# A change to a kernel

A Trainium2 kernel in raw Bass. Each change is traced through the code before it is run; then its result is given, and at the end why.

## The inputs

From the reference program:

~~~python
D_MODEL = 2048
BATCH = 1
SEQ = 256
DEPTH = 1
DEC_BATCH = 8
DEC_SEQ = 1
PAST_LEN = 2048
PAGE_SIZE = 128
EPS = 1e-6
MIX_WIDTH = D_MODEL
GLA_WIDTH = MIX_WIDTH // 2
GDN_WIDTH = MIX_WIDTH - GLA_WIDTH
GLA_HEADS = 4
GLA_DV = GLA_WIDTH // GLA_HEADS
GLA_DK = GLA_DV // 2
GLA_KW = GLA_HEADS * GLA_DK
GLA_GATE_RANK = 16
GLA_GATE_TEMP = 16.0
GDN_HEADS = 8
GDN_DV = GDN_WIDTH // GDN_HEADS
GDN_DK = GDN_DV
GDN_KW = GDN_HEADS * GDN_DK
GDN_VW = GDN_HEADS * GDN_DV
GDN_CONV_DIM = 2 * GDN_KW + GDN_VW
CONV_W = 4
CHUNK = 64
N_MEM = 256
XA_HEADS = 4
XA_HD = D_MODEL // XA_HEADS
D_FF = ((8 * D_MODEL + 767) // 768) * 256
IN_SIZES = (GLA_KW, GLA_KW, GLA_WIDTH, GLA_WIDTH, GLA_GATE_RANK, GDN_CONV_DIM, GDN_VW, GDN_HEADS, GDN_HEADS)
IN_COLS = sum(IN_SIZES)
kernel_name = "hybrid_gla_gdn_memory_decoder"
~~~

The reference program's inputs, by name, type and shape:

~~~text
x_prompt: float32 [1, 256, 2048]
x_sample: float32 [8, 1, 2048]
mem_prompt: float32 [1, 256, 2048]
cache_mem_k: float32 [1, 8, 256, 4, 512]
cache_mem_v: float32 [1, 8, 256, 4, 512]
state_gla: float32 [1, 8, 4, 128, 256]
state_gdn: float32 [1, 8, 8, 128, 128]
state_conv: float32 [1, 8, 3, 3072]
g_mix: float32 [1, 2048]
w_in: float32 [1, 2048, 7200]
gla_w_gate2: float32 [1, 16, 512]
gla_b_gate: float32 [1, 512]
gla_g_out: float32 [1, 256]
gdn_conv_w: float32 [1, 4, 3072]
gdn_a_log: float32 [1, 8]
gdn_dt_bias: float32 [1, 8]
gdn_g_out: float32 [1, 128]
w_out: float32 [1, 2048, 2048]
g_xattn: float32 [1, 2048]
g_mem: float32 [1, 2048]
xa_w_q: float32 [1, 2048, 2048]
xa_w_k: float32 [1, 2048, 2048]
xa_w_v: float32 [1, 2048, 2048]
xa_w_o: float32 [1, 2048, 2048]
g_ffn: float32 [1, 2048]
ffn_w_gate: float32 [1, 2048, 5632]
ffn_w_up: float32 [1, 2048, 5632]
ffn_w_down: float32 [1, 5632, 2048]
g_final: float32 [2048]
~~~

## The kernel

This version passes the check below. Parts that the changes do not touch are left out, as marked.

~~~python
from contextlib import ExitStack
import concourse.bass as bass
from concourse import mybir
F32 = mybir.dt.float32
R32 = mybir.dt.float32r
U32 = mybir.dt.uint32
ACT = mybir.ActivationFunctionType
ALU = mybir.AluOpType
AX_X = mybir.AxisListType.X
ds = bass.ds
P = 128
D = 2048
KT = D // P
T = 256
NB = 8
# ... lines 16 to 83 left out
def build(nc, a, o):
# ... lines 85 to 87 left out
    with ExitStack() as ctx:
# ... lines 89 to 93 left out
        def place(name, shape, dt, at=None):
            n = 4
            for d in shape[1:]:
                n *= d
            if at is None:
                at = Here.at
                Here.at += (n + 31) // 32 * 32
            return nc.alloc_sbuf_tensor_at(name, shape, dt, offset=at)
# ... lines 102 to 107 left out
        LEVELS0 = Here.at
# ... lines 109 to 123 left out
        w_hi = [place(f"w_hi{b}", [P, KT, P], R32) for b in range(2)]
        w_lo = [place(f"w_lo{b}", [P, KT, P], R32) for b in range(2)]
        A0 = Here.at
        act_hi = place("act_hi", [P, KT, TT], R32)
        act_lo = place("act_lo", [P, KT, TT], R32)
        M0 = Here.at
        cv = place("cv", [P, CT, TT], F32)
        gla = place("gla", [P, 32, TT], F32)
        S0 = Here.at
        strip = place("strip", [P, TT], F32)
        tail = place("tail", [P, 11, CT], F32)
        PRE0 = Here.at
        pre = place("pre", [P, 2, CW - 1 + TT], F32)
        G0 = Here.at
        cst = place("cst", [P, CT, 3 * NB], F32)
        cacc = place("cacc", [P, 2, TT], F32)
        B0 = Here.at
        xrows = place("xrows", [P, NC, D], F32, M0)
        xsrow = place("xsrow", [NB, D], F32, M0 + 16384)
        gmix = place("gmix", [KT, P], F32, M0 + 24576)
        grows = place("grows", [87 - KT, P], F32, M0 + 40960)
        cwrows = place("cwrows", [CW * CT, P], F32, M0 + 41472)
        crows = place("crows", [3 * NB, CT * P], F32, M0 + 28672)
        xsq = place("xsq", [P, 4, TT], F32, M0 + 43008)
        UNIT = 16 * P * 4
        gE = [place(f"gE{b}", [P, GH, T], F32, X0 + 4096 + 4096 * b) for b in range(2)]
        gst = place("gst", [P, NB, GH, GDV], F32, C0 + UNIT)
        A1 = C0 + UNIT + 32768
        gq = [place(f"gq{b}", [P, GH, T], F32, B0 + 8192 * b) for b in range(2)]
        gk = [place(f"gk{b}", [P, GH, T], F32, B0 + 8192 * b + 4096) for b in range(2)]
        gb = place("gb", [P, GH, T], F32, X0)
        gsc = place("gsc", [P, GH * NC, P], F32, X0 + 12288)
        gkd = place("gkd", [P, GH, T], F32, B0)
        gkdt = place("gkdt", [P, GH * NC, P], F32, B0 + 8192)
        gqd = place("gqd", [P, GH, P], F32, B0 + 4096)
        gs1 = place("gs1", [P, GH, GDV], F32, B0)
        gsf = place("gsf", [P, GH, GDV], F32, B0 + 12288)
        gz = place("gz", [P, GH, TT], F32, X0 + 4096)
        gaz = place("gaz", [P, GH, TT], F32, X0 + 8320)
        w2 = place("w2", [RANK, GH * GDK], F32, X0 + 12544)
        tails = place("tails", [4 * CT, 3, P], F32, PRE0)
        gvt = place("gvt", [P, NC, GH * GDV], F32, X0 + 4096)
        gvrow = place("gvrow", [NB, GH * GDV], F32, A1)
        ges = place("ges", [P, GH, NB], F32, CONVW0)
        gqe = place("gqe", [P, GH * NB, GH * NB], F32, C0)
        grow = place("grow", [P, GDV], F32, C0 + 4096)
        gkq = place("gkq", [P, GH, NB], F32, G0 + 256)
        gks = place("gks", [P, GH, NB], F32, CONVW0 + 128)
        gel = place("gel", [P, GH, 1], F32, G0 + 512)
        got = place("got", [P, 8, NB], F32, G0 + 544)
        U = place("U", [P, 16, P], F32, C0 + 2 * UNIT)
        LtD = place("LtD", [P, 16, 64], F32, C0)
        T64 = place("T64", [P, 16, 64], F32, C0)
        Tp = place("Tp", [P, 16, BLOCK], F32, C0 + 6144)
        Yd = place("Yd", [P, 16, 64], F32, C0 + 3 * UNIT)
        Z64 = place("Z64", [P, 16, 64], F32, C0 + 3 * UNIT)
        Yp = place("Yp", [P, 16, BLOCK], F32, C0 + 3 * UNIT + 4096)
        Up = place("Up", [P, 16, BLOCK], F32, C0 + 3 * UNIT + 6144)
        low = place("low", [P, P], F32, LEVELS0)
        packed = place("packed", [P, 6, BLOCK], F32, LEVELS0 + 6 * 4 * P)
        strip_of = place("strip_of", [P, 4], F32, LEVELS0 + 6 * 4 * P + 6 * 4 * BLOCK)
        parity = place("parity", [P, 2], F32, LEVELS0 + 6 * 4 * P + 6 * 4 * BLOCK + 32)
        Lt = place("Lt", [P, 16, P], F32, C0 + 4 * UNIT)
        QK = place("QK", [P, 16, P], F32, C0 + 5 * UNIT)
        ktok = place("ktok", [P, 16, P], F32, C0 + 6 * UNIT)
        vb = place("vb", [P, 16, P], F32, C0 + 7 * UNIT)
        rlen = place("rlen", [P, 16, TT], F32, B0 - 8 * TT)
        bst = place("bst", [P, NB, HB, P], F32, RAW0)
        EG = place("EG", [P, HB, P], F32, B0)
        kbg = place("kbg", [P, HB, P], F32, B0 + 4096)
        nw = place("nw", [P, HB, P], F32, B0 + 8192)
        bs1 = place("bs1", [P, HB, P], F32, B0 + 12288)
        uu = place("uu", [P, 16, P], F32, S0)
        bsf = place("bsf", [P, HB, P], F32, B0)
        urow = place("urow", [HB * NB, P], F32, B0 + 4096)
        sbc = place("sbc", [P, 320], F32, C0 + UNIT + 5120)
        sdiag = place("sdiag", [NB, 2, NB, HB], F32, C0 + 8 * UNIT)
        skq = place("skq", [P, NB, HB], F32, C0 + 8 * UNIT + 512)
        su = place("su", [P, NB, HB], F32, C0 + 8 * UNIT)
        gdk0 = place("gdk0", [P, 2, NB * HB], F32, C0 + 8 * UNIT + 256)
# ... lines 204 to 210 stand in the diff
        TILE = 4 * TT
        oa_hi = place("oa_hi", [P, KT // 2, TT], R32, M0 + 32 * TILE)
        oa_lo = place("oa_lo", [P, KT // 2, TT], R32, M0 + 24 * TILE)
        ob_hi = place("ob_hi", [P, KT // 2, TT], R32, M0 + 8 * TILE)
        ob_lo = place("ob_lo", [P, KT // 2, TT], R32, M0 + 16 * TILE)
        ow_hi = place("ow_hi", [P, KT, TT], R32, M0)
        ow_lo = place("ow_lo", [P, KT, TT], R32, M0 + 4 * KT * TT)
        Q0 = M0 + 8 * KT * TT
        q = place("q", [P, KT, TT], F32, Q0)
        kT = place("kT", [P, KT, NM], F32, Q0 + 4 * KT * TT)
        vm = place("vm", [P, 2, D], F32, Q0 + 4 * KT * (TT + NM))
        mrows = place("mrows", [P, 2, D], F32, Q0 + 4 * KT * (TT + NM))
        R1 = Q0 + 4 * KT * (TT + NM) + 8 * D
        pick_row = place("pick_row", [P, NB], R32, R1)
        q_hi = place("q_hi", [P, XH, 4, 2, NB], R32, SSQ0)
        q_both = place("q_both", [P, XH, 4, 2, NB], F32, SSQ0)
        q_rows = place("q_rows", [P, 2, XD], R32, LEVELS0)
        mt = [kT[:, 14 + b, :].rearrange("p (c d) -> p c d", c=2) for b in range(2)]
        early = [kT[:, 4 * b:4 * b + 4, :].rearrange("p (m k) n -> p m (k n)", m=2) for b in range(EARLY)]
        ring = [place(f"ring{b}", [P, 2, XD], F32, A0 + 4096 * b) for b in range(RING)]
        pr = place("pr", [P, XH, KT // XH * TT], F32, Q0)
        prT = place("prT", [P, XH, KT // XH * NM], F32, Q0 + 4 * KT * TT)
        sc_s = sq[:, 0, 0:2 * NB * XH].rearrange("p (m n) -> p m n", m=2)
        p_s = sq[0:NB * XH, 1, 0:NM]
        spread = place("spread", [P, 2, XH, NB * NB], F32, LEVELS0)
        orow = place("orow", [P, XD], F32, Q0 + 4 * KT * TT + 4 * (KT // XH * NM - XD))
        ff_hi = place("ff_hi", [P, HALF_K, TT], R32, M0)
        ff_lo = place("ff_lo", [P, HALF_K, TT], R32, M0 + 4 * HALF_K * TT)
        F0 = M0 + 8 * HALF_K * TT
        g_s = place("g_s", [P, 2, TT], F32, F0)
        u_s = place("u_s", [P, 2, TT], F32, F0 + 8 * TT)
        f_s = place("f_s", [P, 2, TT], F32, F0 + 16 * TT)
        yT = place("yT", [P, 4, TT], F32, A0)
        yrows = place("yrows", [P, NC, D], F32, F0 + 24 * TT)
        ysrow = place("ysrow", [NB, D], F32, A0 + 17408)
        piece = place("piece", [P, 1024], F32, F0 + 24 * TT + 8 * D)
        piece_row = place("piece_row", [P, 1024], F32, F0 + 24 * TT + 8 * D + 4096)
        x_keep = nc.dram_tensor("x_keep", [P, KT * TT], F32, kind="Internal").ap()
        new_rows = nc.dram_tensor("new_rows", [2 * NB, 1024], F32, kind="Internal").ap()
        ps = ctx.enter_context(nc.psum_tensor("ps", [P, 8, 512], F32))
        W4 = 4
        raw_landed = [[sem(f"raw_landed{b}{m}") for m in range(2)] for b in range(2)]
        hi_split = sem("hi_split")
        lo_split = sem("lo_split")
        units_done = sem("units_done")
        acc_free = sem("acc_free")
        rows_landed = sem("rows_landed")
        crows_landed = sem("crows_landed")
        xrows_landed = sem("xrows_landed")
        mrows_landed = sem("mrows_landed")
        second_half_landed = sem("second_half_landed")
        gmix_landed = sem("gmix_landed")
        consts_ready = sem("consts_ready")
        cols_turned = sem("cols_turned")
        cols_ready = sem("cols_ready")
        x_turned = sem("x_turned")
        x_ready = sem("x_ready")
        x_split = sem("x_split")
        pool_order = sem("pool_order")
        sq_ready = sem("sq_ready")
        ssq_zero = sem("ssq_zero")
        m_taken = sem("m_taken")
        x_taken = sem("x_taken")
        kv_out = sem("kv_out")
        scalars_landed = sem("scalars_landed")
        tails_out = sem("tails_out")
        ff_split = sem("ff_split")
        dve_credit = sem("dve_credit")
        ring_landed = [sem(f"ring_landed{b}") for b in range(RING)]
        q_halved = sem("q_halved")
        q_turned = sem("q_turned")
        q_kept = sem("q_kept")
        k_turned = sem("k_turned")
        mt_ready = sem("mt_ready")
        columns_ready = sem("columns_ready")
        gla_done = sem("gla_done")
        srow_done = sem("srow_done")
        gla_gated = sem("gla_gated")
        o_gated = sem("o_gated")
        o_hi = sem("o_hi")
        sx_copied = sem("sx_copied")
        rows_copied = sem("rows_copied")
# ... lines 293 to 487 left out
        for name in ("turned scalars prep gla_pre gla_exp gla_lvl gla_scored gla_picked gla_turned "
# ... lines 489 to 491 left out
                     "gdn_kbg gdn_f gdn_e gdn_out half_hi half_lo half_done o_mixed bst_landed gdn_sx gdn_sbc gdn_sval "
                     "gdn_ub gdn_u norm_sq norm_sum norm_rb silu_g o_ready tails_copied "
# ... lines 494 to 497 left out
        def W(eng, name, n):
            eng.wait_ge(N[name], n)
# ... lines 500 to 597 left out
        def _(sp):
# ... lines 599 to 642 left out
            sp.wait_ge(srow_done, 1)
# ... lines 644 to 828 left out
        def _(pe):
# ... lines 830 to 1009 left out
            def on_state(step):
                m = step // 4
                for h in (2 * (step % 4), 2 * (step % 4) + 1):
                    for j in range(NB // 2):
                        mm = pe.matmul(ps[32 * j:32 * j + 32, 1, 0:P], sqk[:, 2 * j + m, 32 * h:32 * h + 32],
                                       bst[:, 2 * j + m, h, :], start=m == 0 and h == 0, stop=m == 1 and h == HB - 1)
                if step == NB - 1:
                    mm.then_inc(srow_done, 1)
            def norm_sum(t):
                pe.matmul(ps[:, NORM_BANK[t], 0:TT], ones[:, :], nsq[:, 2 * t, :], start=True, stop=False)
                pe.matmul(ps[:, NORM_BANK[t], 0:TT], ones[:, :], nsq[:, 2 * t + 1, :], start=False, stop=True)\
                  .then_inc(N["norm_sum"], 1)
# ... lines 1022 to 1038 left out
            pe.wait_ge(rows_copied, 1)
            for e in range(2):
                mm = turn(ps[:, 5, 256 + e * P:256 + (e + 1) * P], grow[:, e * P:(e + 1) * P])
            mm.then_inc(N["gla_turned"], 1)
            def sample_rows():
                pe.wait_ge(rows_copied, 2)
                turn(ps[:, 1, 192:320], srow[:, :])
                W(pe, "gdn_sx", 1)
                for m in range(2):
                    pe.matmul(ps[:, 1, m * 64:(m + 1) * 64], ones[0:NB, :],
                              sdiag[:, m, :, :].rearrange("p b h -> p (b h)"), start=True, stop=True)
                pe.matmul(ps[:, 1, 2 * 64:3 * 64], ones[:, :], skq[:, :, :].rearrange("p b h -> p (b h)"),
                          start=True, stop=True).then_inc(N["gdn_sbc"], 1)
            def first_product(half):
                for i in range(4):
                    at = block_of(i)
                    mm = pe.matmul(ps[at, HALF_BANK[half], 0:8 * BLOCK], ident[at, at], Lt[at, 8 * half:8 * half + 8, at],
                                   start=True, stop=True)
                mm.then_inc(N["tyuy_done"], 1)
            def left_product(l, half):
                W(pe, "inv_ready", ready(l - 1, half))
                if l == 2:
                    W(pe, "y_copied", picked(1, half))
                for n in range(8):
                    v = 8 * half + n
                    for p in range(2):
                        at = rows_of(p)
                        mm = pe.matmul(ps[at, HALF_BANK[half], n * BLOCK:(n + 1) * BLOCK], LtD[at, v, :], Tp[at, v, :],
                                       start=True, stop=True)
                mm.then_inc(N["y_done"], 1)
            def right_product(l, half):
                W(pe, "y_copied", picked(l, half))
                for n in range(8):
                    v = 8 * half + n
                    for p in range(2):
                        at = rows_of(p)
                        mm = pe.matmul(ps[at, HALF_BANK[half], n * BLOCK:(n + 1) * BLOCK], Yd[at, v, :], Up[at, v, :],
                                       start=True, stop=True)
                mm.then_inc(N["tyuy_done"], 1)
            def left_of_blocks(half):
                W(pe, "inv_ready", ready(SQUARE_LEVELS, half))
                for n in range(8):
                    v = 8 * half + n
                    for i in (0, 2):
                        mm = pe.matmul(block_ps(i + 1, half, n), Lt[block_of(i), v, block_of(i + 1)], Tp[block_of(i), v, :],
                                       start=True, stop=True)
                mm.then_inc(N["y_done"], 1)
            def right_of_blocks(half):
                W(pe, "y_copied", picked(SQUARE_LEVELS + 1, half))
                for n in range(8):
                    v = 8 * half + n
                    pe.matmul(block_ps(1, half, n), Up[block_of(1), v, :], Yp[block_of(1), v, :], start=True, stop=True)
                    for i in (0, 2):
                        mm = pe.matmul(block_ps(i, half, n), Yp[block_of(i + 1), v, :], Up[block_of(i + 1), v, :],
                                       start=True, stop=True)
                mm.then_inc(N["tyuy_done"], 1)
            def left_of_halves(half):
                W(pe, "inv_ready", ready(SQUARE_LEVELS + 1, half))
                W(pe, "u_spread", 3 * half + 2)
                for n in range(8):
                    v = 8 * half + n
                    mm = pe.matmul(ps[64:P, HALF_BANK[half], 64 * n:64 * n + 64], Lt[0:64, v, 64:P], T64[0:64, v, :],
                                   start=True, stop=True)
                mm.then_inc(N["y_done"], 1)
            def right_of_halves(half):
                W(pe, "y_copied", picked(LEVELS - 1, half))
                W(pe, "u_spread", 3 * half + 3)
                for n in range(8):
                    v = 8 * half + n
                    mm = pe.matmul(ps[0:64, HALF_BANK[half], 64 * n:64 * n + 64], Z64[64:P, v, :], U[64:P, v, 64:P],
                                   start=True, stop=True)
                mm.then_inc(N["tyuy_done"], 1)
            def first_outputs(g):
                W(pe, "inv_ready", ready(LEVELS - 1, g))
                for n in range(4):
                    h = 4 * g + n
                    pe.matmul(unit_ps(g, n), kbg[:, h, :], U[:, 2 * h + 1, :], start=True, stop=True)
                    mm = pe.matmul(unit_ps(2 + g, n), U[:, 2 * h, :], vb[:, 2 * h, :], start=True, stop=True)
                mm.then_inc(N["gdn_f"], 1)
            W(pe, "gdn_lt", 1)
# ... lines 1119 to 1131 stand in the diff
            norm_sum(1)
            left_product(2, 0)
            norm_sum(2)
# ... lines 1135 to 1161 stand in the diff
                W(pe, "gdn_kbg", 2 + g)
                for n in range(4):
                    h = 4 * g + n
                    pe.matmul(unit_ps(4 + g, n), ktok[:, 2 * h, :], uu[:, 2 * h, :], start=True, stop=True)
                    mm = pe.matmul(unit_ps(6 + g, n), uu[:, 2 * h, :], QK[:, 2 * h, :], start=True, stop=True)
                mm.then_inc(N["gdn_f"], 1)
            for g in range(2):
                W(pe, "gdn_e", g + 3)
                for n in range(4):
                    h = 4 * g + n
                    pe.matmul(unit_ps(g, n), U[:, 2 * h + 1, :], vb[:, 2 * h + 1, :], start=True, stop=False)
                    mm = pe.matmul(unit_ps(g, n), nw[:, h, :], bs1[:, h, :], start=False, stop=True)
                mm.then_inc(N["gdn_f"], 1)
            W(pe, "gdn_sval", 1)
            turn(ps[0:NB * HB, 2, 0:P], su[:, :, :].rearrange("p b h -> p (b h)")).then_inc(N["gdn_u"], 1)
            for g in range(2):
                W(pe, "gdn_e", g + 5)
                for n in range(4):
                    h = 4 * g + n
                    pe.matmul(unit_ps(4 + g, n), bs1[:, h, :], cv[:, h, P:T], start=True, stop=False)
                    pe.matmul(unit_ps(4 + g, n), uu[:, 2 * h + 1, :], QK[:, 2 * h + 1, :], start=False, stop=True)
                    mm = pe.matmul(unit_ps(6 + g, n), ktok[:, 2 * h + 1, :], uu[:, 2 * h + 1, :], start=True, stop=True)
                mm.then_inc(N["gdn_f"], 1)
            def head_sums(g):
                ph = PH["w_out"]
                W(pe, "norm_sq", g + 2)
                banks = (acc(ph, 2), acc(ph, 3)) if g == 0 else (4, 5)
                for t in range(4):
                    mm = pe.matmul(ps[:, banks[t // 2], (t % 2) * T:(t % 2 + 1) * T], ones[:, :], osq[:, 4 * g + t, 0:T],
                                   start=True, stop=True)
                if g == 1:
                    mm = pe.matmul(ps[:, 6, 0:64], ones[:, :], osq[:, :, T:TT], start=True, stop=True)
                mm.then_inc(N["norm_sum"], 1)
            W(pe, "o_ready", 2)
            W(pe, "gdn_ub", 1)
            head_sums(0)
            half_products(pe, 0, 0, 0, 4)
            head_sums(1)
            half_products(pe, 0, 0, 4, 8)
            W(pe, "norm_rb", GH + 1 + 1)
            half_products(pe, 2, 0)
            half_products(pe, 1, 0)
            half_products(pe, 3, 0)
            W(pe, "o_ready", 4)
            for u in range(4):
                half_products(pe, u, 1)
            with pe.Fori(1, PH["w_out"].loops) as i:
                for u in range(4):
                    out_products(pe, i, u)
            pe.wait_ge(acc_free, PH["x_q"].t0 + ACC_CREDIT)
            def first_even(h):
                p = KEYS_AT[QUERY_AT[h]][0] if h else 0
                return p + p % 2
            def turn_query(h):
                pe.wait_ge(q_halved, h + 1 + 1)
                if h:
                    W(pe, "s_dot", first_even(h) - 2 + 1 + 2)
                for d in range(4):
                    mm = turn(ps[0:2 * NB, 6, d * P:(d + 1) * P], q_both[:, h, d, :, :].rearrange("p m b -> p (m b)"))
                mm.then_inc(q_turned, 1)
            def spread_query(n):
                W(pe, "s_dot", n + 1)
                for h in range(XH):
                    if n == first_even(h):
                        pe.wait_ge(q_kept, h + 1)
                h, b = n // NB, n % NB
                mm = pe.matmul(ps[:, 6 + n % 2, :], pick_row[:, b:b + 1].broadcast_to([P, P]), q_rows[:, h % 2, :],
                               start=True, stop=True)
                mm.then_inc(N["s_qb"], 1)
            def turn_keys(g):
                rows_wait(pe, 0, g)
                if g:
                    W(pe, "att_pT", g)
                pe.wait_ge(k_kept, 2 * g + 2)
                for d in range(4):
                    for c in range(2):
                        mm = turn(ps[:, 4 + d // 2, (d % 2) * NM + c * P:(d % 2) * NM + (c + 1) * P],
                                  vm[:, c, g * XD + d * P:g * XD + (d + 1) * P])
                mm.then_inc(k_turned, 1)
            def scores(h):
# ... lines 1242 to 1322 left out
            for j in range(KT):
                if j == 4:
                    pe.wait_ge(rows_copied, 3)
# ... lines 1326 to 1406 left out
        def _(act):
# ... lines 1408 to 1457 left out
            def run_with_pieces(half, take, nxt):
                ph = PH[f"gu{half}"]
                def step(i, u, store, more):
# ... lines 1461 to 1466 left out
                for u in range(4):
                    step(0, u, False, True)
                with act.Fori(1, NB) as i:
                    for u in range(4):
                        step(i, u, True, True)
                for u in range(4):
                    step(NB, u, True, False)
                for i in range(NB + 1, ph.loops - 1):
                    for u in range(4):
                        step(i, u, False, False)
# ... lines 1477 to 1587 left out
                act.activation(gkdt[:, 4 * m:4 * m + 4, :], heads_of(4 + m), ACT.Copy).then_inc(N["gla_tok"], 1)
            for m in range(2):
                act.activation(gvt[:, 0, m * 512:(m + 1) * 512], ps[:, 6 + m, :], ACT.Copy).then_inc(N["gla_tok"], 1)
            W(act, "gla_turned", 2)
            for m in range(2):
                act.activation(gvt[:, 1, m * 512:(m + 1) * 512], ps[:, 2 + m, :], ACT.Copy).then_inc(N["gla_tok"], 1)
            W(act, "gla_turned", 3)
            for m in range(2):
                act.activation(gvrow[:, m * 512:(m + 1) * 512], ps[0:NB, 6 + m, :], ACT.Copy).then_inc(N["gla_tok"], 1)
            W(act, "gla_mm", 1)
            for m in range(2):
                ins = act.activation(gs1[:, 2 * m:2 * m + 2, :], ps[:, m, :].rearrange("p (h v) -> p h v", h=2), ACT.Copy)
            ins.then_inc(N["gla_s"], 1)
            act.wait_ge(acc_free, PH["w_out"].t0 + ACC_CREDIT)
            for m in range(2):
                v = gla[:, 16 + 8 * m:24 + 8 * m, :]
                act.activation(v, v, ACT.Silu).then_inc(N["silu_g"], 1)
            def keys_taken(g):
                W(act, "gdn_turned", g + 1)
                act.activation(ktok[:, 4 * g:4 * g + 4, :], heads_of(TURN_BANK[g]), ACT.Copy).then_inc(N["gdn_ktok"], 1)
            keys_taken(0)
            W(act, "silu_g", 2)
            for e in range(2):
                v = gla[:, 16 + e:24:2, :]
                act.activation(v, v, ACT.Copy, scale=cols[:, GAIN_GLA + e:GAIN_GLA + e + 1]).then_inc(N["silu_g"], 1)
            for g in range(1, 4):
                keys_taken(g)
            v = gla[:, 24:32, :]
            act.activation(v, v, ACT.Copy, scale=cols[:, GAIN_GDN:GAIN_GDN + 1]).then_inc(N["silu_g"], 1)
            def rows_taken():
                W(act, "gla_smm", 2)
                act.activation(grow[:, :], ps[:, 5, 0:GDV], ACT.Copy).then_inc(rows_copied, 1)
            def decay_exps(g):
                W(act, "gdn_dmin", g + 1)
                W(act, "gdn_pair", g + 1)
                act.activation(EG[:, 2 * g:2 * g + 2, :],
                               ps[:, 4 * (g % 2), :].rearrange("p (h c t) -> p h c t", h=2, c=2)[:, :, 1, :], ACT.Exp)
                act.activation(QK[:, 4 * g:4 * g + 4, :], QK[:, 4 * g:4 * g + 4, :], ACT.Exp).then_inc(N["gdn_dexp"], 1)
            rstd_gla = nsq[:, 1:8:2, :]
            def log_taken(t):
                W(act, "norm_sum", t + 1)
                act.activation(nsq[:, 2 * t + 1, :], ps[:, NORM_BANK[t], 0:TT], ACT.Ln, bias=consts[:, 0:1], scale=1.0 / GDV)\
                   .then_inc(N["norm_rb"], 1)
            def by_parity(dst, half):
                for e in range(2):
                    ins = act.activation(dst[:, 8 * half:8 * half + 8, block_of(e)], packed_ps(half), ACT.Copy,
                                         scale=parity[:, e:e + 1])
                ins.then_inc(N["y_copied"], 1)
            def factor_kept(half):
                W(act, "inv_ready", ready(0, half))
                by_parity(LtD, half)
            def left_kept(l, half):
                W(act, "y_done", lefts(l, half))
                if l <= SQUARE_LEVELS:
                    by_parity(Yd, half)
                elif l == SQUARE_LEVELS + 1:
                    act.activation(Yp[:, 8 * half:8 * half + 8, :], packed_ps(half), ACT.Copy).then_inc(N["y_copied"], 1)
                else:
                    act.activation(Z64[64:P, 8 * half:8 * half + 8, :],
                                   ps[64:P, HALF_BANK[half], :].rearrange("p (u t) -> p u t", u=8), ACT.Copy)\
                       .then_inc(N["y_copied"], 1)
            def spread(dst, src, half, strips):
                for b in strips:
                    ins = act.activation(dst[:, 8 * half:8 * half + 8, block_of(b)], src[:, 8 * half:8 * half + 8, :], ACT.Copy,
                                         scale=strip_of[:, b:b + 1])
                ins.then_inc(N["u_spread"], 1)
            def small_spread(half):
                W(act, "inv_ready", ready(SQUARE_LEVELS, half))
                spread(U, Up, half, (1, 3))
            def rest_spread(half):
                act.activation(T64[0:BLOCK, 8 * half:8 * half + 8, 0:BLOCK], Tp[0:BLOCK, 8 * half:8 * half + 8, :], ACT.Copy)
                act.activation(T64[0:64, 8 * half:8 * half + 8, BLOCK:64], Tp[0:64, 8 * half:8 * half + 8, :], ACT.Copy,
                               scale=strip_of[0:64, 1:2]).then_inc(N["u_spread"], 1)
                spread(U, Up, half, (0, 2))
            decay_exps(0)
            rows_taken()
            decay_exps(1)
            act.wait_ge(gla_done, 1)
            act.activation(nsq, gla[:, 0:8, :], ACT.Square).then_inc(N["norm_sq"], 1)
            decay_exps(2)
# ... lines 1668 to 1696 stand in the diff
                act.wait_ge(gla_gated, 2 * m + 2)
                act.activation(oa_hi[:, 4 * m:4 * m + 4, :], gla[:, 16 + 4 * m:20 + 4 * m, :], ACT.Copy).then_inc(o_hi, 1)
            for g in range(2):
                W(act, "gdn_f", g + 1)
                act.activation(nw[:, 4 * g:4 * g + 4, :], heads_of(g), ACT.Copy, scale=-1.0)
                act.activation(uu[:, 8 * g:8 * g + 8:2, :], heads_of(2 + g), ACT.Copy).then_inc(N["gdn_e"], 1)
            gated_hi(0)
            for g in range(2):
                W(act, "gdn_f", g + 3)
                act.activation(bs1[:, 4 * g:4 * g + 4, :], heads_of(4 + g), ACT.Copy)
                act.activation(cv[:, 4 * g:4 * g + 4, 0:P], heads_of(6 + g), ACT.Copy).then_inc(N["gdn_e"], 1)
            gated_hi(1)
            W(act, "gdn_sval", 1)
            half_split_hi(act, 0, 0)
            for g in range(2):
                W(act, "gdn_f", g + 5)
                act.activation(uu[:, 8 * g + 1:8 * g + 8:2, :], heads_of(g), ACT.Copy).then_inc(N["gdn_e"], 1)
            W(act, "gdn_u", 1)
            act.activation(urow[:, :], ps[0:NB * HB, 2, 0:P], ACT.Copy).then_inc(N["gdn_ub"], 1)
            for u in HALF_ORDER[1:]:
                half_split_hi(act, u, 0)
            for g in range(2):
                W(act, "gdn_out", 2 * g + 1)
                act.activation(osq[:, 4 * g:4 * g + 4, :], cv[:, 4 * g:4 * g + 4, :], ACT.Square).then_inc(N["norm_sq"], 1)
            for g in range(2):
                W(act, "norm_sum", GH + g + 1)
                banks = (acc(PH["w_out"], 2), acc(PH["w_out"], 3)) if g == 0 else (4, 5)
                for t in range(2):
                    ins = act.activation(osq[:, 4 * g + 2 * t:4 * g + 2 * t + 2, 0:T],
                                         ps[:, banks[t], :].rearrange("p (h t) -> p h t", h=2), ACT.Ln,
                                         bias=consts[:, 0:1], scale=1.0 / P)
                if g == 1:
                    ins = act.activation(osq[:, :, T:TT], ps[:, 6, 0:64].rearrange("p (h b) -> p h b", h=8),
                                         ACT.Ln, bias=consts[:, 0:1], scale=1.0 / P)
                ins.then_inc(N["norm_rb"], 1)
            W(act, "norm_rb", GH + 1 + 2)
            for g in range(2):
                act.activation(osq[:, 4 * g:4 * g + 4, :], osq[:, 4 * g:4 * g + 4, :], ACT.Exp, scale=-0.5)\
                   .then_inc(N["norm_rb"], 1)
            half_split_hi(act, 0, 1)
            for g in range(2):
                act.wait_ge(o_gated, g + 1)
                act.activation(ob_hi[:, 4 * g:4 * g + 4, :], gla[:, 24 + 4 * g:28 + 4 * g, :], ACT.Copy).then_inc(o_hi, 1)
            for u in range(1, 4):
                half_split_hi(act, u, 1)
            ph = PH["w_out"]
            split(ph, 1, 0)
            split(ph, 1, 1)
            with act.Fori(1, ph.loops - 1) as i:
                for u in range(4):
                    split(ph, i, u + 2) if u < 2 else split(ph, i + 1, u - 2)
            i = ph.loops - 1
            for u in range(4):
                split(ph, i, u + 2) if u < 2 else split(PH["x_q"], 0, u - 2)
            def memory_rstd():
                act.wait_ge(mrows_landed, 16)
                for c in range(NC):
                    act_link(act, act.activation(q[:, 8:16, 0:T], mrows[:, c, :].rearrange("p (k t) -> p k t", k=8),
                                                 ACT.Square, accum_out=small[:, MSUM, c:c + 1]))
                act_link(act, act.activation(small[:, MRSTD, 0:2], small[:, MSUM, 0:2], ACT.Ln, scale=1.0 / D,
                                             bias=consts[:, 0:1]))
                act_link(act, act.activation(small[:, MRSTD, 0:2], small[:, MRSTD, 0:2], ACT.Exp, scale=-0.5))
            def keep_rows(g, v):
                if v:
                    W(act, "k_out", 16 * (g + 1))
                ph = PH["mem_v" if v else "mem_k"]
                act.wait_ge(units_done, ph.u0 + 4 * g + 4 + UNIT_CREDIT)
                for c in range(2):
                    act.activation(vm[:, c, g * XD:(g + 1) * XD], ps[:, (ph.t0 + 2 * g + c) % 4, :], ACT.Copy,
                                   scale=small[:, MRSTD, c:c + 1]).then_inc(acc_free, 1)
            def keep_columns(g):
                act.wait_ge(k_turned, g + 1)
                if g == 0:
                    W(act, "s_dot", EARLY_PIECES + 2)
                for m in range(2):
                    act.activation(flat(kT[:, 4 * g + 2 * m:4 * g + 2 * m + 2, :]), ps[:, 4 + m, :], ACT.Copy).then_inc(k_kept, 1)
            def exponentials(h):
                W(act, "att_max", h + 1)
                for c in range(NC):
                    ins = act.activation(pr[:, h, c * NM:(c + 1) * NM], ps[:, 4, c * NM:(c + 1) * NM], ACT.Exp, scale=SCALE,
# ... lines 1777 to 1779 left out
            for n in range(3 * KT):
# ... lines 1781 to 1806 left out
                if n == 3 * KT - 1:
                    W(act, "s_o", NB)
                    act.activation(orow[:, :], ps[:, 6, :], ACT.Copy).then_inc(rows_copied, 1)
# ... lines 1810 to 1865 left out
        def _(dve):
# ... lines 1867 to 2203 left out
            def sample_outputs():
                dve.wait_ge(sx_copied, 1)
                decay, beta, dots = sbc[:, 0:64], sbc[:, 64:128], sbc[:, 128:192]
                dve.tensor_copy(gdk0[:, 0, :], decay)
                dve.tensor_copy(gdk0[:, 1, :].rearrange("p (b h) -> p b h", h=HB), on_samples(cv[:, 8:16, T:TT]))
                prod = sbc[:, 192:320].rearrange("p (n s) -> p s n", s=2)
# ... lines 2210 to 2453 left out
~~~

## The check

Each version is built for the chip and then run in the instruction-level simulator with its race detector on. The run must end, and the outputs must be finite and agree with the reference within bounds. A version can fail by a data race, a semaphore race, a deadlock, NaN or inf, wrong values, a read of memory that it has not written, or a refusal by the build. The simulator fills memory that was never written with NaN and refuses most reads of bytes that still belong to an earlier tile.

## Change 1, to the kernel above

~~~diff
--- before.py
+++ after.py
@@ -204,7 +204,7 @@
         gdk = place("gdk", [P, 2, NB * HB], F32, M0 + 83456 + 64)
         so = place("so", [P, NB, HB], F32, C0 + UNIT + 7168)
         skq2 = place("skq2", [P, NB, HB], F32, C0 + UNIT + 7680)
-        srow = place("srow", [P, P], F32, B0 + 6144)
+        srow = place("srow", [P, P], F32, LEVELS0 + 4 * P)
         sqk = cv[:, 16:24, 0:T]
         nsq = gla[:, 8:16, :]
         osq = cv[:, 8:16, :]
@@ -1119,13 +1119,12 @@
             pairs(2)
             pe.wait_ge(columns_ready, 2)
             pe.wait_ge(N["bst_landed"], 16)
-            for step in range(4):
+            for step in range(3):
                 on_state(step)
             W(pe, "gdn_lt", 2)
             pairs(3)
             first_product(0)
-            for step in range(4, NB):
-                on_state(step)
+            on_state(3)
             W(pe, "norm_sq", 1)
             W(pe, "gdn_lt", 3)
             norm_sum(0)
@@ -1135,27 +1134,31 @@
             right_product(2, 0)
             W(pe, "gdn_lt", 4)
             first_product(1)
+            norm_sum(3)
             for l in range(3, SQUARE_LEVELS + 1):
                 left_product(l, 0)
                 left_product(l - 1, 1)
                 right_product(l, 0)
                 right_product(l - 1, 1)
             left_of_blocks(0)
-            sample_rows()
-            norm_sum(3)
+            on_state(4)
+            on_state(5)
             left_product(SQUARE_LEVELS, 1)
             right_of_blocks(0)
             right_product(SQUARE_LEVELS, 1)
+            on_state(6)
             left_of_halves(0)
+            on_state(7)
             left_of_blocks(1)
             right_of_halves(0)
             right_of_blocks(1)
             W(pe, "gdn_kbg", 1)
-            pe.wait_ge(sx_copied, 1)
             W(pe, "norm_rb", GH)
             first_outputs(0)
             left_of_halves(1)
+            sample_rows()
             right_of_halves(1)
+            pe.wait_ge(sx_copied, 1)
             first_outputs(1)
             for g in range(2):
                 W(pe, "gdn_e", g + 1)
@@ -1668,29 +1671,30 @@
             factor_kept(0)
             decay_exps(3)
             left_kept(2, 0)
-            act.wait_ge(srow_done, 1)
-            act.activation(srow[:, :], ps[:, 1, 0:P], ACT.Copy).then_inc(rows_copied, 1)
             log_taken(0)
+            factor_kept(1)
             log_taken(1)
-            factor_kept(1)
             log_taken(2)
             for l in range(3, SQUARE_LEVELS + 1):
                 left_kept(l, 0)
                 left_kept(l - 1, 1)
+                if l == 3:
+                    log_taken(3)
             small_spread(0)
             left_kept(SQUARE_LEVELS + 1, 0)
-            W(act, "gdn_sbc", 1)
-            act.activation(sbc[:, :], ps[:, 1, 0:320], ACT.Copy).then_inc(sx_copied, 1)
-            log_taken(3)
             left_kept(SQUARE_LEVELS, 1)
             rest_spread(0)
             small_spread(1)
             left_kept(LEVELS - 1, 0)
             left_kept(SQUARE_LEVELS + 1, 1)
             rest_spread(1)
+            act.wait_ge(srow_done, 1)
+            act.activation(srow[:, :], ps[:, 1, 0:P], ACT.Copy).then_inc(rows_copied, 1)
             W(act, "norm_rb", GH)
             act.activation(rstd_gla, rstd_gla, ACT.Exp, scale=-0.5).then_inc(N["norm_rb"], 1)
             left_kept(LEVELS - 1, 1)
+            W(act, "gdn_sbc", 1)
+            act.activation(sbc[:, :], ps[:, 1, 0:320], ACT.Copy).then_inc(sx_copied, 1)
             W(act, "norm_rb", GH + 1)
             act.wait_ge(N["state_out"], 16)
             def gated_hi(m):
~~~

### Trace

**Step 1. Hunks in order.**
- `srow`: address from `B0 + 6144` to `LEVELS0 + 4 * P`, same shape, 512 bytes per partition.
- PE, start: `on_state(0..2)` before `pairs(3)`, `on_state(3)` after `first_product(0)`; steps 4 to 7 leave this place. PSUM bank 1, `srow_done`.
- PE, middle: `norm_sum(3)` moves up to after `first_product(1)`; `on_state(4..7)` are spread among the block products; `sample_rows()` goes between `left_of_halves(1)` and `right_of_halves(1)`; the `sx_copied` wait moves from before `first_outputs(0)` to before `first_outputs(1)`.
- ACT: the `srow` copy moves after `rest_spread(1)`; `factor_kept(1)` goes ahead of `log_taken(1)`; `log_taken(3)` moves into the loop at l == 3; the `sbc` copy moves after `left_kept(LEVELS - 1, 1)`.

**Step 2. New bytes of `srow`.** It covers LEVELS0+512 to LEVELS0+1024. `low` is [P, P] F32, so it ends at +512. `packed` starts at 6\*4\*128 = +3072; `strip_of` and `parity` lie above that. No overlap with these. `q_rows` (4096 bytes) and `spread` (2\*4\*64\*4 = 2048 bytes) do cover it. `q_rows` follows the query turns, which PE issues after the w_out loop, long past `turn(ps[:, 1, 192:320], srow[:, :])`; `spread` shares bytes with `q_rows` and serves the same late attention stage. Its first writer is not printed. Lines 102 to 107 and 109 to 123 are left out too, so an unlisted tenant of 512 to 1024 cannot be excluded.

The old place, B0+6144, lies inside `kbg` (B0+4096 to B0+8192). PE now reads `kbg` in `first_outputs(0)` before it reads `srow`, so the old address would have collided. The move removes that.

**Step 3. Bank 1 accumulation.** Step 0 has m = 0 and h = 0, 1, so `start` is true at h == 0 for each j, one per quadrant at 32\*j. Step 3 covers h = 6, 7; step 4 begins m = 1 with `start` false; step 7 ends at h = 7 with `stop` and increments `srow_done` to 1. Order on PE remains 0 to 7, so the sum is unchanged if nothing else starts in bank 1 meanwhile.

Could `norm_sum` or a half product use bank 1? `NORM_BANK` and `HALF_BANK` are not printed. In the passing order, `norm_sum(0)` followed `on_state(7)` with no wait on the `srow` copy, which ACT did after `left_kept(2, 0)`; a start in bank 1 would have overwritten the sum before that copy, and `norm_sum(1)` is placed likewise, while `norm_sum(2)`, after `left_product(2, 0)`, would have raced with the copy. `norm_sum(3)` followed `sample_rows()` directly, before the `sbc` copy was known complete, so it is not bank 1 either. Half products also ran between `sample_rows()` and the `sx_copied` wait. None of these banks can be 1, and the `first_mm` clearing of bits, which the Trainium skill's PSUM page limits to one bank and the written quadrants, does not reach the open sum.

**Step 4. Inputs of the longer sum.** `sqk` is `cv[:, 16:24, 0:T]`, the place of `ob_lo`, written only with the gated outputs. `bst` sits at RAW0, and SP has `sp.wait_ge(srow_done, 1)`, so what SP issues after it is held until step 7. Does anything before step 7 need that later SP work? The printed waits on PE up to `on_state(7)` are `inv_ready`, `y_copied`, `u_spread` and earlier ones; no weight wait stands there. No cycle appears.

**Step 5. `norm_sum(3)` earlier.** Data: `nsq` is squared under `norm_sq` 1, already awaited. Its bank: `right_product(2, 0)` waits for `left_kept(2, 0)`, which on ACT follows `decay_exps(3)`; `gdn_lt` 4 is awaited as well. So ACT's earlier bank reads and the last pair are behind it. One question remains: if `NORM_BANK[3]` repeated bank 0, 1 or 2 of that list, `log_taken(0)` to `log_taken(2)` would not be ordered before it now, whereas formerly `right_product(3, 0)` gave that order. The list is left out; with eight banks, bank 1 and two half banks taken, five remain for four sums, so distinct banks fit.

**Step 6. ACT order.** `factor_kept(1)` needs `inv_ready` from `first_product(1)`, whose PE predecessors need `factor_kept(0)`, `left_kept(2, 0)` and `gdn_lt` 4, and no log. `y_copied` keeps its sequence: factor 0, left 2/0, factor 1, left 3/0. `log_taken(3)` waits for `norm_sum` 4, which PE gives before `left_product(3, 0)`. `norm_rb` reaches GH in the loop; the Exp then takes it to GH+1, as before.

**Step 7. The late chain.** `u_spread` runs 1, 2, 3 for half 0 and 4, 5, 6 for half 1. PE: `left_of_halves(1)` needs 5, given by `rest_spread(1)`. ACT then copies `srow` once `srow_done` is 1, met long before; `rows_copied` goes from 1 to 2. ACT's `left_kept(LEVELS - 1, 1)` needs `left_of_halves(1)`, which precedes `sample_rows()` on PE. PE passes `rows_copied` 2 and `gdn_sx`, writes bank 1, increments `gdn_sbc`, then goes to `right_of_halves(1)`, which needs ACT's `y_copied` already given. ACT copies `sbc`, `sx_copied` becomes 1, PE goes on. No cycle between PE and ACT.

**Step 8. Bank guard.** `first_outputs(0)` uses `unit_ps(0, n)` and `unit_ps(2, n)`; ACT reads them as `heads_of(0)` and `heads_of(2)`. `first_outputs(1)` uses 1 and 3. If the first argument is the bank, only the second call touches bank 1, and the moved wait stands directly before it. The `srow` copy and PE's rewrite of bank 1 are separated by `rows_copied` 2.

**Step 9. DVE.** `sample_outputs` waits for `sx_copied`, now late. Should its call come before DVE's work for `left_of_halves(1)`, or before `gdn_kbg` 1 if DVE makes that, DVE would stall and PE with it. The call is not printed. Its result `gdn_sval` is first awaited on PE after `gdn_e` 4 and on ACT after `gated_hi(1)`, which leaves room for a late call. `su` and `gdk0` overwrite `sdiag` and `skq` only after `sx_copied`, so their longer lives are covered. Likewise any `gdn_sbc` wait ahead of `kbg` would close a cycle; none is printed.

**Step 10. Weighing.** No fault follows from the printed lines. Residual risks are the DVE position of `sample_outputs` (a deadlock), then a repeated `NORM_BANK` entry or a hidden tenant at LEVELS0+512 (a race). The riskiest new access is the late rewrite and read of bank 1, closed by `pe.wait_ge(rows_copied, 2)` and by `pe.wait_ge(sx_copied, 1)` before `first_outputs(1)`. The forecast is a pass.

Verdict before the run: it passes the check (chance of passing: 72 in 100).

### Result

The version passed the check. It also gave the right result on a Trainium2 chip.

## Why change 1 passed

A near version read memory that it had not written, or went out of bounds:

~~~text
RuntimeError: Attempt to read data for sbuf tensor kbg_130 (id: 87) accessed memory that's potentially conflicting with
  - srow_144 (line 101, 
~~~

From that version to this one:

~~~diff
--- before.py
+++ after.py
@@ -205,5 +205,5 @@
         so = place("so", [P, NB, HB], F32, C0 + UNIT + 7168)
         skq2 = place("skq2", [P, NB, HB], F32, C0 + UNIT + 7680)
-        srow = place("srow", [P, P], F32, B0 + 6144)
+        srow = place("srow", [P, P], F32, LEVELS0 + 4 * P)
         sqk = cv[:, 16:24, 0:T]
         nsq = gla[:, 8:16, :]
~~~

The easiest place to break was the storage of `srow`. `kbg` is `[P, HB, P]` F32 at `B0 + 4096`: 8\*128\*4 = 4096 bytes, up to `B0 + 8192`. The old `srow` took 512 bytes from `B0 + 6144`, which is exactly head 4 of `kbg`.

In the kernel before the change, ACT copied `srow` early, right after `left_kept(2, 0)`, and PE finished with it long before `first_outputs`. The writer of `kbg` is not printed. The change puts the copy after `rest_spread(1)` and `sample_rows()` after `first_outputs(0)`, so `srow` now lives while `kbg` is still needed.

`LEVELS0 + 4 * P` keeps it right: bytes 512 to 1024 lie past `low` (which ends at 512) and below `packed` (at 3072). The near version differs in that line only, and its message names a `kbg` read that conflicts with `srow`. By the bytes the read is likely in `first_outputs(1)`, whose first `kbg[:, h, :]` has h = 4. The rule, most reads of bytes that still belong to another tensor are refused, comes from the message and the check.

Bank 1 is kept by `pe.wait_ge(rows_copied, 2)` and by `pe.wait_ge(sx_copied, 1)` before `first_outputs(1)`.

The trace in hindsight. Step 2 decided it: the old address collides with `kbg`, the new one misses `low` and `packed`, and of the printed tenants only the late `q_rows` and `spread` cover it.

Its reason is false: "PE now reads `kbg` in `first_outputs(0)` before it reads `srow`, so the old address would have collided". That call reads heads 0 to 3, `B0 + 4096` to `B0 + 6144`, and does not touch the old `srow`. The shared head 4 is read in `first_outputs(1)`, after ACT's write of `srow`.

Steps 2, 5, 8 and 9 left doubts on unprinted lines: a tenant at `LEVELS0 + 512`, `NORM_BANK`, the meaning of `unit_ps`, the place of `sample_outputs`. Step 5's count of free banks showed only that distinct banks fit. The pass settles these for the checker, and the right result on the chip agrees.

To carry over. When a copy into a hand-placed buffer is moved later, intersect its byte range with each buffer live over the new span, and find which slice, and so which call, reads the shared bytes.
